# A change to a kernel

A Trainium2 kernel in Tile. Each change is traced through the code before it is run; then its result is given, and at the end why.

## The inputs

From the reference program:

~~~python
D_MODEL = 1024
BATCH = 1
SEQ = 256
DEPTH = 1
GRID_W = 64
D_MIX = D_MODEL
HEAD_DIM = 64
N_Q_HEADS = 8
N_KV_HEADS = 2
GQA_GROUP = N_Q_HEADS // N_KV_HEADS
ATTN_W = N_Q_HEADS * HEAD_DIM
KV_W = N_KV_HEADS * HEAD_DIM
LRU_W = D_MIX - ATTN_W
LRU_BLOCKS = 8
LRU_BW = LRU_W // LRU_BLOCKS
LRU_C = 8.0
CONV_W = 4
CONV_PAD_L = 2
ROPE_THETA = 10000.0
ROPE_HALF = HEAD_DIM // 2
Q_BLOCK = 128
N_EXPERTS = 32
TOP_K = 4
D_FF = D_MODEL
SWIGLU_ALPHA = 1.702
SWIGLU_LIMIT = 7.0
MOE_BLOCK = 256
NORM_EPS = 1e-5
IN_W = ATTN_W + 2 * KV_W + 2 * LRU_W
kernel_name = 'hybrid_attn_rglru_moe_encoder'
_drawn_inputs = setup_inputs
def setup_inputs(seed: int = 0) -> dict:
    key = jax.random.key(seed)
    ks = jax.random.split(key, 32)
    f32 = jnp.float32
    L = DEPTH
    def nrm(k, shape, fan_in):
        return jax.random.normal(k, shape, f32) * (fan_in ** -0.5)
    def gain(k, shape):
        return 1.0 + 0.05 * jax.random.normal(k, shape, f32)
    def bias(k, shape, s=0.01):
        return s * jax.random.normal(k, shape, f32)
    u = jax.random.uniform(ks[10], (L, 2, LRU_W), f32, minval=0.9, maxval=0.999)
    sgm = u ** (1.0 / LRU_C)
    lru_lam = jnp.log(sgm) - jnp.log1p(-sgm)
    return {
        'x': jax.random.normal(ks[0], (BATCH, SEQ, D_MODEL), f32),
        'norm1_g': gain(ks[1], (L, D_MODEL)),
        'w_in': nrm(ks[2], (L, D_MODEL, IN_W), D_MODEL),
        'q_norm_g': gain(ks[3], (L, HEAD_DIM)),
        'k_norm_g': gain(ks[4], (L, HEAD_DIM)),
        'conv_w': nrm(ks[5], (L, CONV_W, LRU_W), CONV_W),
        'conv_b': bias(ks[6], (L, LRU_W)),
        'lru_wa': nrm(ks[7], (L, 2, LRU_BLOCKS, LRU_BW, LRU_BW), LRU_BW),
        'lru_ba': bias(ks[8], (L, 2, LRU_W), 0.1),
        'lru_wi': nrm(ks[9], (L, 2, LRU_BLOCKS, LRU_BW, LRU_BW), LRU_BW),
        'lru_bi': bias(ks[11], (L, 2, LRU_W), 0.1),
        'lru_lam': lru_lam,
        'attn_out_g': gain(ks[12], (L, ATTN_W)),
        'lru_out_g': gain(ks[13], (L, LRU_W)),
        'w_out': nrm(ks[14], (L, D_MIX, D_MODEL), D_MIX),
        'norm2_g': gain(ks[15], (L, D_MODEL)),
        'w_router': nrm(ks[16], (L, D_MODEL, N_EXPERTS), D_MODEL),
        'b_router': bias(ks[17], (L, N_EXPERTS)),
        'w_gate': nrm(ks[18], (L, N_EXPERTS, D_MODEL, D_FF), D_MODEL),
        'b_gate': bias(ks[19], (L, N_EXPERTS, D_FF)),
        'w_up': nrm(ks[20], (L, N_EXPERTS, D_MODEL, D_FF), D_MODEL),
        'b_up': bias(ks[21], (L, N_EXPERTS, D_FF)),
        'w_down': nrm(ks[22], (L, N_EXPERTS, D_FF, D_MODEL), D_FF),
        'b_down': bias(ks[23], (L, N_EXPERTS, D_MODEL)),
        'final_g': gain(ks[24], (D_MODEL,)),
    }
def setup_inputs(seed=0):
    import zlib
    import numpy as np
    out = dict(_drawn_inputs(seed))
    spreads = {}
    factors = {'b_gate': 8.0, 'b_up': 23.963, 'b_down': 8.0}
    for name, (base, spread) in spreads.items():
        noise = np.random.default_rng([zlib.crc32(name.encode()), seed]).standard_normal(out[name].shape)
        drawn = base * np.exp(spread * noise) if base else spread * noise
        out[name] = __import__('jax').numpy.asarray(drawn.astype(out[name].dtype))
    for name, factor in factors.items():
        out[name] = (out[name] * factor).astype(out[name].dtype)
    return out
~~~

## The kernel

This version passes the check below.

~~~python
import math
from contextlib import ExitStack
import numpy as np
import concourse.bass as bass
import concourse.tile as tile
from concourse import mybir
from concourse.masks import make_identity
F32 = mybir.dt.float32
BF = mybir.dt.bfloat16
I32 = mybir.dt.int32
AF = mybir.ActivationFunctionType
OP = mybir.AluOpType
AX = mybir.AxisListType
PSUM = bass.MemoryType.PSUM
ET = mybir.EngineType
D = 1024
T = 256
NT = T // 128
KC = D // 128
NH = 8
NKV = 2
HD = 64
LW = 512
LC = LW // 128
E = 32
TOPK = 4
FF = 1024
IN_W = 1792
GRID_W = 64
RING = 19
LIMIT = 7.0
ALPHA = 1.702
def rope_table():
    m = HD // 4
    inv = np.float32(10000.0) ** (-np.arange(m, dtype=np.float32) / np.float32(m))
    tok = np.arange(T)
    pos = np.stack([tok // GRID_W, tok % GRID_W], 1).astype(np.float32)
    ang = (pos[:, :, None] * inv[None, None, :].astype(np.float32)).astype(np.float32)
    cs = np.stack([np.cos(ang), np.sin(ang)], 1).astype(np.float32)
    return np.ascontiguousarray(np.repeat(cs[:, :, :, None, :], 2, axis=3).reshape(T, 2, HD))
def bc(ap, shape):
    return ap.to_broadcast(shape)
def body(ctx, tc, A, out):
    nc = tc.nc
    V, S, G, PE = nc.vector, nc.scalar, nc.gpsimd, nc.tensor
    ring = ctx.enter_context(tc.tile_pool(name="ring", bufs=RING))
    cst = ctx.enter_context(tc.tile_pool(name="cst", bufs=1))
    ctx.enter_context(tc.manual_schedule())
    def slot(shape, dt=F32):
        return ring.tile(shape, dt, name="w", tag="w")
    x1 = slot([128, NT, D])
    x_d = A["x"][0].rearrange("(t p) d -> p t d", p=128)
    for t in range(NT):
        nc.sync.dma_start(x1[:, t, :], x_d[:, t, :])
    w_in_d = A["w_in"][0].rearrange("(k p) n -> p k n", p=128)
    wi = {}
    for i in (3, 4, 0, 1, 2, 5, 6):
        wi[i] = slot([128, KC, 256])
        nc.sync.dma_start(wi[i], w_in_d[:, :, i * 256:(i + 1) * 256])
    rows = [("conv_w", 16), ("conv_b", 4), ("lru_ba", 8), ("lru_bi", 8), ("lru_lam", 8),
            ("norm2_g", 8), ("attn_out_g", 4), ("lru_out_g", 4)]
    n1row = cst.tile([KC, 128], F32, name="n1row")
    nc.scalar.dma_start(n1row, A["norm1_g"][0].rearrange("(n p) -> n p", p=128))
    n1 = cst.tile([128, KC], F32, name="n1")
    prow = cst.tile([128, 128], F32, name="prow")
    G.memset(prow, 0.0)
    off = {}
    r0 = 0
    for nm, n in rows:
        a = A[nm][0]
        src = a.rearrange("(n p) -> n p", p=128) if len(a.shape) == 1 else a.rearrange("j (n p) -> (j n) p", p=128)
        nc.scalar.dma_start(prow[r0:r0 + n, :], src)
        off[nm] = r0
        r0 += n
    wr = cst.tile([128, KC, E], F32, name="wr")
    br = cst.tile([128, E], F32, name="br")
    xn2 = cst.tile([128, NT, D], F32, name="xn2")
    b3 = cst.tile([96, 2, FF], BF, name="b3")
    ident = cst.tile([128, 128], F32, name="ident")
    make_identity(nc, ident)
    magic = cst.tile([128, 20], I32, name="magic")
    V.memset(magic, 0x5F3759DF)
    ones = cst.tile([128, 128], F32, name="ones")
    V.memset(ones, 1.0)
    upper = cst.tile([128, 128], F32, name="upper")
    iota = cst.tile([128, 4, 64], F32, name="iota")
    emask = cst.tile([96, E], BF, name="emask")
    e4 = cst.tile([128, E], F32, name="e4")
    def late_constants():
        G.memset(upper, 1.0)
        G.affine_select(out=upper, in_=upper, pattern=[[1, 128]], compare_op=OP.is_gt, fill=0.0,
                        base=0, channel_multiplier=-1)
        G.iota(iota, pattern=[[1, 256]], base=1, channel_multiplier=0, allow_small_or_imprecise_dtypes=True)
        G.tensor_tensor(e4, ident[:, 0:32], ident[:, 32:64], OP.add)
        G.tensor_tensor(e4, e4, ident[:, 64:96], OP.add)
        G.tensor_copy(emask, e4[0:96])
        G.tensor_tensor(e4, e4, ident[:, 96:128], OP.add)
        nc.gpsimd.dma_start(wr, A["w_router"][0].rearrange("(k p) e -> p k e", p=128))
        nc.gpsimd.dma_start(br, A["b_router"].to_broadcast([128, E]))
    pos = cst.tile([128, NT, E], F32, name="pos")
    gates = cst.tile([128, NT, E], F32, name="gates")
    cnti = cst.tile([1, E], I32, name="cnti")
    prm = cst.tile([128, 128], F32, name="prm")
    def pcol(nm, i=0):
        return prm[:, off[nm] + i: off[nm] + i + 1]
    def pcols(nm, n, i=0):
        return prm[:, off[nm] + i: off[nm] + i + n]
    def rsqrt(pool, ss, n, scale, eps):
        v = pool.tile([128, n], F32, name=f"rs_v{n}")
        y = pool.tile([128, n], F32, name=f"rs_y{n}", bufs=4 if n < 20 else 1)
        q = pool.tile([128, n], F32, name=f"rs_q{n}")
        V.tensor_scalar(v, ss, scale, eps, op0=OP.mult, op1=OP.add)
        yi = y.bitcast(I32)
        V.tensor_scalar(yi, v.bitcast(I32), 1, None, op0=OP.logical_shift_right)
        V.tensor_tensor(yi, magic[:, :n], yi, OP.subtract)
        for _ in range(3):
            V.tensor_tensor(q, y, y, OP.mult)
            V.scalar_tensor_tensor(q, q, -0.5, v, op0=OP.mult, op1=OP.mult)
            V.scalar_tensor_tensor(y, q, 1.5, y, op0=OP.add, op1=OP.mult)
        return y
    w_out_d = A["w_out"][0].rearrange("(c k p) n -> c p k n", k=2, p=128)
    srcs = [A[n][0].rearrange("e (c k p) n -> e c p k n", k=2, p=128) for n in ("w_gate", "w_up", "w_down")]
    plan = [("o", 0, c) for c in (2, 3, 0, 1)] + [(m, e, c) for e in range(E) for m in range(3) for c in range(4)]
    loaded = {}
    def prefetch(n):
        for _ in range(n):
            m, e, c = plan.pop(0)
            s = slot([128, 2, D])
            nc.sync.dma_start(s, w_out_d[c] if m == "o" else srcs[m][e, c])
            loaded[m, e, c] = s
    def weights(m, e):
        while (m, e, 3) not in loaded:
            prefetch(1)
        return [loaded.pop((m, e, c)) for c in range(4)]
    gs = cst.tile([128, NT, 1], F32, name="gs")
    g = locals()
    front(tc, A, g)
    experts(tc, A, out, g)
def front(tc, A, g):
    nc = tc.nc
    V, S, G, PE = nc.vector, nc.scalar, nc.gpsimd, nc.tensor
    cst, slot, x1, wi = g["cst"], g["slot"], g["x1"], g["wi"]
    ident, ones, prm, prow = g["ident"], g["ones"], g["prm"], g["prow"]
    pcol, pcols, off, rsqrt = g["pcol"], g["pcols"], g["off"], g["rsqrt"]
    prefetch, weights = g["prefetch"], g["weights"]
    xn2, wr, br, b3 = g["xn2"], g["wr"], g["br"], g["b3"]
    n1 = g["n1"]
    pos, gates, cnti, upper, e4 = g["pos"], g["gates"], g["cnti"], g["upper"], g["e4"]
    with ExitStack() as ctx:
        fr = ctx.enter_context(tc.tile_pool(name="fr", bufs=1))
        pp = ctx.enter_context(tc.tile_pool(name="pf", bufs=8, space=PSUM))
        def ps(shape, dt=F32):
            return pp.tile(shape, dt, name="ps", tag="ps")
        wg = fr.tile([128, 2, 2, LC, 64], F32, name="wg")
        for kd_, nm in enumerate(("lru_wa", "lru_wi")):
            nc.gpsimd.dma_start(wg[:, kd_], A[nm][0].rearrange("d (c n) i j -> (n i) d c j", n=2))
        rope = fr.tile([128, NT, 2, HD], F32, name="rope")
        nc.gpsimd.dma_start(rope, A["rope"].rearrange("(t p) c d -> p t c d", p=128))
        qkg = fr.tile([128, 2, HD], F32, name="qkg")
        nc.gpsimd.dma_start(qkg[:, 0, :], A["q_norm_g"].to_broadcast([128, HD]))
        nc.gpsimd.dma_start(qkg[:, 1, :], A["k_norm_g"].to_broadcast([128, HD]))
        ss1 = fr.tile([128, NT], F32, name="ss1")
        xT = slot([128, KC, T])
        for t in range(NT):
            S.activation(xn2[:, t, :], x1[:, t, :], AF.Square, accum_out=ss1[:, t:t + 1])
        def x_trans(t):
            r = []
            for kg in range(2):
                p = ps([128, 4, 128])
                for k in range(4):
                    kk = kg * 4 + k
                    PE.transpose(p[:, k, :], x1[:, t, kk * 128:(kk + 1) * 128], ident)
                r.append(p)
            return r
        px = x_trans(0)
        pt = ps([128, KC])
        PE.transpose(pt, g["n1row"], ident[0:KC, 0:KC])
        V.tensor_copy(n1, pt)
        px += x_trans(1)
        for i, p in enumerate(px):
            t, kg = i // 2, i % 2
            V.tensor_tensor(xT[:, kg * 4:kg * 4 + 4, t * 128:(t + 1) * 128], p,
                            bc(n1[:, kg * 4:kg * 4 + 4, None], [128, 4, 128]), OP.mult)
        rstd1 = rsqrt(fr, ss1, NT, 1.0 / D, 1e-5)
        rbc = fr.tile([128, T], F32, name="rbc")
        bl = slot([32, 2, FF])
        nc.gpsimd.dma_start(bl[:, 0, :], A["b_gate"][0])
        nc.gpsimd.dma_start(bl[:, 1, :], A["b_up"][0])
        prefetch(4)
        xu = fr.tile([128, LC, 260], F32, name="xu")
        xc = fr.tile([128, LC, T], F32, name="xc")
        G.memset(xu, 0.0)
        g["late_constants"]()
        def proj_channel(i, h):
            p = ps([128, T])
            for k in range(KC):
                PE.matmul(p, lhsT=wi[i][:, k, h * 128:(h + 1) * 128], rhs=xT[:, k, :],
                          start=k == 0, stop=k == KC - 1)
            return p
        for c in range(LC):
            p = proj_channel(3 + c // 2, c % 2)
            if c == 0:
                pt = ps([128, 128])
                PE.transpose(pt, prow, ident)
                V.tensor_copy(prm, pt)
                pb = ps([128, NT, 128])
                for t in range(NT):
                    PE.matmul(pb[:, t, :], lhsT=bc(rstd1[:, t:t + 1], [128, 128]), rhs=ident, start=True, stop=True)
                S.activation(rbc, pb.rearrange("p a b -> p (a b)"), AF.Copy)
            V.tensor_tensor(xu[:, c, 2:2 + T], p, rbc, OP.mult)
            S.activation(xc[:, c, :], xu[:, c, 0:T], AF.Identity, scale=pcol("conv_w", c),
                         bias=pcol("conv_b", c))
            for j in range(1, 4):
                V.scalar_tensor_tensor(xc[:, c, :], xu[:, c, j:j + T], pcol("conv_w", j * LC + c),
                                       xc[:, c, :], op0=OP.mult, op1=OP.add)
        lam = pcols("lru_lam", 8)
        cc = fr.tile([128, 8], F32, name="cc")
        cch = fr.tile([128, 8], F32, name="cch")
        e1 = fr.tile([128, 8], F32, name="e1")
        e2 = fr.tile([128, 8], F32, name="e2")
        e3 = fr.tile([128, 8], F32, name="e3")
        S.activation(e1, lam, AF.Abs)
        S.activation(e1, e1, AF.Exp, scale=-1.0)
        V.tensor_scalar(e2, e1, 2.0, None, op0=OP.add)
        V.reciprocal(e2, e2)
        V.tensor_tensor(e1, e1, e2, OP.mult)
        V.tensor_tensor(e2, e1, e1, OP.mult)
        V.tensor_scalar(e3, e2, 1.0 / 17, 1.0 / 15, op0=OP.mult, op1=OP.add)
        for n in (13, 11, 9, 7, 5, 3, 1):
            V.tensor_tensor(e3, e3, e2, OP.mult)
            V.tensor_scalar(e3, e3, 1.0 / n, None, op0=OP.add)
        V.scalar_tensor_tensor(e3, e3, -8.0, e1, op0=OP.mult, op1=OP.mult)
        V.tensor_scalar(e2, lam, 0.0, 4.0, op0=OP.min, op1=OP.mult)
        V.tensor_tensor(cc, e3, e2, OP.add)
        V.tensor_scalar(cch, cc, 0.5, None, op0=OP.mult)
        hb = fr.tile([128, 16], F32, name="hb")
        V.tensor_scalar(hb, pcols("lru_ba", 16), 0.5, None, op0=OP.mult)
        tq = fr.tile([128, NT, 2, HD], F32, name="tq")
        G.tensor_scalar(qkg[:, 0, :], qkg[:, 0, :], HD ** -0.5, None, op0=OP.mult)
        for t in range(NT):
            G.tensor_tensor(tq[:, t], rope[:, t], bc(qkg[:, 0:1, :], [128, 2, HD]), OP.mult)
            G.tensor_tensor(rope[:, t], rope[:, t], bc(qkg[:, 1:2, :], [128, 2, HD]), OP.mult)
        tk = rope
        b2 = fr.tile([32, 2, FF], BF, name="b2")
        G.tensor_copy(b3[0:32], bl)
        G.tensor_tensor(bl, bl, b3[0:32], OP.subtract)
        G.tensor_copy(b2, bl)
        G.tensor_tensor(bl, bl, b2, OP.subtract)
        G.tensor_copy(b3[32:64], b2)
        G.tensor_copy(b3[64:96], bl)
        hq = slot([128, NT, 768])
        rr = slot([128, 3, 640])
        def proj_token(i):
            p = ps([128, NT, 256])
            for t in range(NT):
                for k in range(KC):
                    PE.matmul(p[:, t, :], lhsT=xT[:, k, t * 128:(t + 1) * 128], rhs=wi[i][:, k, :],
                              start=k == 0, stop=k == KC - 1)
            return p
        def evac_token(i, p):
            for t in range(NT):
                S.activation(hq[:, t, i * 256:(i + 1) * 256], p[:, t, :], AF.Copy, scale=rstd1[:, t:t + 1])
        def head_ss(lo, n, dst):
            for t in range(NT):
                S.activation(rr[:, 0, t * 256:t * 256 + n * HD], hq[:, t, lo:lo + n * HD], AF.Square)
                V.tensor_reduce(dst[:, t], rr[:, 0, t * 256:t * 256 + n * HD].rearrange("p (h d) -> p h d", d=HD),
                                axis=AX.X, op=OP.add)
        evac_token(2, proj_token(2))
        ssk = fr.tile([128, NT, NKV], F32, name="ssk")
        ssq = fr.tile([128, NT, NH], F32, name="ssq")
        kd = fr.tile([128, NT, NKV, 2, HD], F32, name="kd")
        head_ss(512, NKV, ssk)
        rk = rsqrt(fr, ssk.rearrange("p a b -> p (a b)"), NT * NKV, 1.0 / HD, 1e-6)
        for t in range(NT):
            kh = hq[:, t, 512:640].rearrange("p (h d) -> p h d", d=HD)
            V.tensor_tensor(kh, kh, bc(rk[:, t * 2:t * 2 + 2, None], [128, 2, HD]), OP.mult)
            a, b = rr[:, 1, 0:128], rr[:, 2, 0:128]
            for x_, u in ((a, 0), (b, 1)):
                V.tensor_tensor(x_.rearrange("p (h d) -> p h d", d=HD), kh, bc(tk[:, t, u:u + 1, :], [128, 2, HD]),
                                OP.mult)
            a4 = a.rearrange("p (h a f i) -> p h a f i", h=2, f=2, i=16)
            b4 = b.rearrange("p (h a f i) -> p h a f i", h=2, f=2, i=16)
            for u in range(2):
                o4 = kd[:, t, :, u].rearrange("p h (a f i) -> p h a f i", f=2, i=16)
                V.tensor_tensor(o4[..., 0, :], a4[..., 0, :], b4[..., 1, :], OP.subtract)
                V.tensor_tensor(o4[..., 1, :], a4[..., 1, :], b4[..., 0, :], OP.add)
        TH = slot([128, 2, LC, T])
        TI = slot([128, 2, LC, T])
        AA = slot([128, 2, LC, T])
        for c in range(LC):
            for d in range(2):
                p = ps([128, 2, T])
                for kd_ in range(2):
                    for n in range(2):
                        sl = slice(n * 64, n * 64 + 64)
                        PE.matmul(p[sl, kd_, :], lhsT=wg[sl, kd_, d, c, :], rhs=xc[sl, c, :], start=True, stop=True)
                j = d * LC + c
                S.activation(TH[:, d, c, :], p[:, 0, :], AF.Tanh, scale=0.5, bias=hb[:, j:j + 1])
                S.activation(TI[:, d, c, :], p[:, 1, :], AF.Tanh, scale=0.5, bias=hb[:, 8 + j:9 + j])
                S.activation(AA[:, d, c, :], TH[:, d, c, :], AF.Exp, scale=cc[:, j:j + 1], bias=cc[:, j:j + 1])
                S.activation(TH[:, d, c, :], TH[:, d, c, :], AF.Tanh, scale=cch[:, j:j + 1], bias=cch[:, j:j + 1])
        S.activation(TH, TH, AF.Sqrt, scale=-1.0)
        for d in range(2):
            V.scalar_tensor_tensor(TI[:, d], TI[:, d], 1.0, xc, op0=OP.add, op1=OP.mult)
        def rope_q(i):
            lo = i * 256
            for t in range(NT):
                src = hq[:, t, lo:lo + 256].rearrange("p (h d) -> p h d", d=HD)
                a, b = rr[:, 1, 0:256], rr[:, 2, 0:256]
                for x_, u in ((a, 0), (b, 1)):
                    V.tensor_tensor(x_.rearrange("p (h d) -> p h d", d=HD), src,
                                    bc(tq[:, t, u:u + 1, :], [128, 4, HD]), OP.mult)
                a4 = a.rearrange("p (g f i) -> p g f i", f=2, i=16)
                b4 = b.rearrange("p (g f i) -> p g f i", f=2, i=16)
                o4 = hq[:, t, lo:lo + 256].rearrange("p (g f i) -> p g f i", f=2, i=16)
                V.tensor_tensor(o4[:, :, 0, :], a4[:, :, 0, :], b4[:, :, 1, :], OP.subtract)
                V.tensor_tensor(o4[:, :, 1, :], a4[:, :, 1, :], b4[:, :, 0, :], OP.add)
        for i in range(2):
            evac_token(i, proj_token(i))
            head_ss(i * 256, 4, ssq[:, :, i * 4:i * 4 + 4])
            rope_q(i)
        rq = rsqrt(fr, ssq.rearrange("p a b -> p (a b)"), NT * NH, 1.0 / HD, 1e-6)
        prefetch(2)
        gg = slot([128, 2, LC, T])
        gx, gt = gg[:, 0], gg[:, 1]
        def gate_proj(h):
            cs = slice(2 * h, 2 * h + 2)
            for c in range(2 * h, 2 * h + 2):
                p = proj_channel(5 + h, c % 2)
                V.tensor_tensor(gx[:, c, :], p, rbc, OP.mult)
            S.activation(gt[:, cs], gx[:, cs], AF.Square)
            V.tensor_scalar(gt[:, cs], gt[:, cs], 0.044715, 1.0, op0=OP.mult, op1=OP.add)
            V.tensor_tensor(gt[:, cs], gt[:, cs], gx[:, cs], OP.mult)
            S.activation(gt[:, cs], gt[:, cs], AF.Tanh, scale=math.sqrt(2.0 / math.pi))
        qT = fr.tile([128, 4, T], F32, name="qT")
        kT = fr.tile([128, NKV, T], F32, name="kT")
        def k_trans():
            p = ps([128, NKV, NT, 128])
            for v in range(NKV):
                for t in range(NT):
                    PE.transpose(p[:, v, t, :], kd[:, t, v].rearrange("p u d -> p (u d)"), ident)
            S.activation(kT.rearrange("p a b -> p (a b)"), p.rearrange("p v a b -> p (v a b)"), AF.Copy)
        def q_trans(t):
            p = ps([128, 4, 128])
            for j in range(4):
                PE.transpose(p[:, j, :], hq[:, t, j * 128:(j + 1) * 128], ident)
            S.activation(qT[:, :, t * 128:(t + 1) * 128], p, AF.Copy)
        at = fr.tile([128, LC, 128], F32, name="at")
        mx = fr.tile([128, NT, 8], F32, name="mx")
        sm = fr.tile([128, NT, 8], F32, name="sm")
        ssa = fr.tile([128, NT], F32, name="ssa")
        mT = slot([128, KC, T])
        pso = {}
        def scores(t, v):
            pv = [ps([128, 2, T]) for _ in range(2)]
            for jj in range(2):
                for u in range(2):
                    sl = slice(u * 64, u * 64 + 64)
                    PE.matmul(pv[u][:, jj, :], lhsT=qT[sl, 2 * v + jj, t * 128:(t + 1) * 128],
                              rhs=kT[sl, v, :], start=True, stop=True)
            for u in range(2):
                V.tensor_reduce(mx[:, t, 4 * v + u:4 * v + u + 3:2], pv[u], axis=AX.X, op=OP.max)
            hs = slice(4 * v, 4 * v + 4)
            f = rq[:, t * 8 + 4 * v:t * 8 + 4 * v + 4]
            V.scalar_tensor_tensor(mx[:, t, hs], mx[:, t, hs], -1.0, f, op0=OP.mult, op1=OP.mult)
            pb = slot([128, 2, 4, T])
            for h in range(4):
                hh = 4 * v + h
                S.activation(pb[:, 0, h, :], pv[h % 2][:, h // 2, :], AF.Exp, scale=f[:, h:h + 1],
                             bias=mx[:, t, hh:hh + 1], accum_out=sm[:, t, hh:hh + 1])
            return pb
        def normalize(t, v, pb):
            hs = slice(4 * v, 4 * v + 4)
            V.reciprocal(sm[:, t, hs], sm[:, t, hs])
            for h in range(4):
                V.tensor_scalar(pb[:, 0, h, :], pb[:, 0, h, :], sm[:, t, 4 * v + h:4 * v + h + 1], None, op0=OP.mult)
        def p_trans(pb):
            pr = pb[:, 0]
            pT = pb[:, 1].rearrange("p h (kc q) -> p h kc q", kc=2)
            for hh in range(2):
                p = ps([128, 2, 2, 128])
                for h2 in range(2):
                    for kc in range(2):
                        PE.transpose(p[:, h2, kc, :], pr[:, hh * 2 + h2, kc * 128:(kc + 1) * 128], ident)
                if hh == 0:
                    V.tensor_copy(pT[:, 0:2], p)
                else:
                    S.activation(pT[:, 2:4], p, AF.Copy)
        def attend(t, v, pb):
            if t not in pso:
                pso[t] = ps([128, 4, 128])
            po = pso[t]
            pT = pb[:, 1].rearrange("p h (kc q) -> p h kc q", kc=2)
            for c in range(2):
                for kc in range(2):
                    for h2 in range(2):
                        PE.matmul(po[h2 * 64:h2 * 64 + 64, 2 * v + c, :],
                                  lhsT=hq[:, kc, 640 + v * 64:640 + v * 64 + 64],
                                  rhs=pT[:, c * 2 + h2, kc, :], start=kc == 0, stop=kc == 1)
        def attend_end(t):
            po = pso[t]
            V.tensor_tensor(mT[:, 0:4, t * 128:(t + 1) * 128], po,
                            bc(pcols("attn_out_g", 4)[:, :, None], [128, 4, 128]), OP.mult)
            S.activation(at, po, AF.Square)
            at1 = fr.tile([128, 128], F32, name="at1")
            V.tensor_reduce(at1, at.rearrange("p c q -> p q c"), axis=AX.X, op=OP.add)
            return at1
        def attend_ss(t, at1):
            p = ps([128, 1])
            PE.matmul(p, lhsT=at1, rhs=ones[:, 0:1], start=True, stop=True)
            V.tensor_copy(ssa[:, t:t + 1], p)
        k_trans()
        gate_proj(0)
        q_trans(0)
        pb00 = scores(0, 0)
        pb01 = scores(0, 1)
        q_trans(1)
        gate_proj(1)
        normalize(0, 0, pb00)
        normalize(0, 1, pb01)
        for d in range(2):
            V.scalar_tensor_tensor(TH[:, d], AA[:, d], 1.0, TH[:, d], op0=OP.add, op1=OP.mult)
            V.tensor_tensor(TI[:, d], TI[:, d], TH[:, d], OP.mult)
        p_trans(pb00)
        p_trans(pb01)
        for c in range(LC):
            V.tensor_tensor_scan(TH[:, 0, c, :], AA[:, 0, c, :], TI[:, 0, c, :], 0.0, op0=OP.mult, op1=OP.add)
            V.tensor_tensor_scan(TH[:, 1, c, ::-1], AA[:, 1, c, ::-1], TI[:, 1, c, ::-1], 0.0,
                                 op0=OP.mult, op1=OP.add)
        attend(0, 0, pb00)
        attend(0, 1, pb01)
        pb10 = scores(1, 0)
        pb11 = scores(1, 1)
        V.tensor_tensor(TH[:, 0], TH[:, 0], TH[:, 1], OP.add)
        V.scalar_tensor_tensor(gx, gt, 1.0, gx, op0=OP.add, op1=OP.mult)
        V.scalar_tensor_tensor(gx, TH[:, 0], 0.25, gx, op0=OP.mult, op1=OP.mult)
        for c in range(LC):
            S.activation(mT[:, LC + c, :], gx[:, c, :], AF.Copy, scale=pcol("lru_out_g", c))
        S.activation(gt, gx, AF.Square)
        normalize(1, 0, pb10)
        normalize(1, 1, pb11)
        at0 = attend_end(0)
        gs1 = fr.tile([128, T], F32, name="gs1")
        V.tensor_reduce(gs1, gt.rearrange("p c q -> p q c"), axis=AX.X, op=OP.add)
        wo = weights("o", 0)
        ssl = fr.tile([128, NT], F32, name="ssl")
        def out_proj(half, t, d):
            p = ps([128, 512])
            for k in range(4):
                kk = half * 4 + k
                PE.matmul(p, lhsT=mT[:, kk, t * 128:(t + 1) * 128],
                          rhs=wo[kk // 2][:, kk % 2, d * 512:(d + 1) * 512], start=k == 0, stop=k == 3)
            return p
        def out_add(p, rs, t, d):
            xs = x1[:, t, d * 512:(d + 1) * 512]
            V.scalar_tensor_tensor(xs, p, rs[:, t:t + 1], xs, op0=OP.mult, op1=OP.add)
        pl0 = [out_proj(1, 0, d) for d in range(2)]
        pl_ = ps([128, NT])
        for t in range(NT):
            PE.matmul(pl_[:, t:t + 1], lhsT=gs1[:, t * 128:(t + 1) * 128], rhs=ones[:, 0:1], start=True, stop=True)
        V.tensor_copy(ssl, pl_)
        rml = rsqrt(fr, ssl, NT, 1.0 / LW, 1e-5)
        for d in range(2):
            out_add(pl0[d], rml, 0, d)
        attend_ss(0, at0)
        p_trans(pb10)
        p_trans(pb11)
        p = out_proj(1, 1, 0)
        out_add(p, rml, 1, 0)
        attend(1, 0, pb10)
        attend(1, 1, pb11)
        at1 = attend_end(1)
        p = out_proj(1, 1, 1)
        out_add(p, rml, 1, 1)
        attend_ss(1, at1)
        rma = rsqrt(fr, ssa, NT, 1.0 / LW, 1e-5)
        ss2 = fr.tile([128, NT, 2], F32, name="ss2")
        x2T = slot([128, KC, T])
        rstd2 = [None, None]
        def x2_sq(t, d):
            S.activation(xn2[:, t, d * 512:(d + 1) * 512], x1[:, t, d * 512:(d + 1) * 512], AF.Square,
                         accum_out=ss2[:, t, d:d + 1])
        def x2_trans(t, kg):
            p = ps([128, 4, 128])
            for k in range(4):
                kk = kg * 4 + k
                PE.transpose(p[:, k, :], x1[:, t, kk * 128:(kk + 1) * 128], ident)
            return p
        def x2_evac(p, t, kg):
            V.tensor_tensor(x2T[:, kg * 4:kg * 4 + 4, t * 128:(t + 1) * 128], p,
                            bc(pcols("norm2_g", 4, kg * 4)[:, :, None], [128, 4, 128]), OP.mult)
        def x2_rstd(t):
            V.tensor_tensor(ss2[:, t, 0:1], ss2[:, t, 0:1], ss2[:, t, 1:2], OP.add)
            rstd2[t] = rsqrt(fr, ss2[:, t, 0:1], 1, 1.0 / D, 1e-5)
        pa = {}
        for t in range(NT):
            for d in range(2):
                p = out_proj(0, t, d)
                out_add(p, rma, t, d)
                x2_sq(t, d)
                if t == 1 and d == 0:
                    for kg in range(2):
                        x2_evac(x2_trans(0, kg), 0, kg)
                    x2_rstd(0)
                    S.activation(xn2[:, 0, :], x1[:, 0, :], AF.Copy, scale=rstd2[0])
                if t == 1:
                    pa[d] = x2_trans(1, d) if d == 0 else None
        pa[1] = x2_trans(1, 1)
        x2_evac(pa[0], 1, 0)
        for k in range(4):
            S.activation(x2T[:, 4 + k, 128:256], pa[1][:, k, :], AF.Copy, scale=pcol("norm2_g", 4 + k))
        x2_rstd(1)
        plt = ps([128, T])
        for kk in range(2):
            for q in range(4):
                k = kk * 4 + q
                PE.matmul(plt[q * 32:(q + 1) * 32, :], lhsT=wr[:, k, :], rhs=x2T[:, k, :],
                          start=kk == 0, stop=kk == 1)
        lgT = fr.tile([128, T], F32, name="lgT")
        S.activation(lgT, plt, AF.Copy)
        pl = ps([128, NT, E])
        for t in range(NT):
            PE.matmul(pl[:, t, :], lhsT=lgT[:, t * 128:(t + 1) * 128], rhs=e4, start=True, stop=True)
        S.activation(xn2[:, 1, :], x1[:, 1, :], AF.Copy, scale=rstd2[1])
        lg = fr.tile([128, NT, E], F32, name="lg")
        m8 = fr.tile([128, NT, 8], F32, name="m8")
        for t in range(NT):
            V.scalar_tensor_tensor(lg[:, t], pl[:, t], rstd2[t], br, op0=OP.mult, op1=OP.add)
            V.max(out=m8[:, t], in_=lg[:, t])
        sel = fr.tile([128, NT, E], F32, name="sel")
        eq = fr.tile([128, NT, E], F32, name="eq")
        pre = fr.tile([128, NT, E], F32, name="pre")
        need = fr.tile([128, NT, 1], F32, name="need")
        thr = bc(m8[:, :, TOPK - 1:TOPK], [128, NT, E])
        V.tensor_tensor(sel, lg, thr, OP.is_gt)
        V.tensor_tensor(eq, lg, thr, OP.is_equal)
        V.tensor_reduce(need, sel, axis=AX.X, op=OP.add)
        for t in range(NT):
            V.tensor_tensor_scan(pre[:, t], ones[:, 0:E], eq[:, t], 0.0, op0=OP.mult, op1=OP.add)
        V.tensor_tensor(pre, pre, bc(need, [128, NT, E]), OP.add)
        V.scalar_tensor_tensor(eq, pre, float(TOPK), eq, op0=OP.is_le, op1=OP.mult)
        V.tensor_tensor(sel, sel, eq, OP.add)
        pk = ps([128, NT, E])
        PE.matmul(pk[:, 0], lhsT=upper, rhs=sel[:, 0], start=True, stop=True)
        PE.matmul(pk[:, 1], lhsT=ones, rhs=sel[:, 0], start=True, stop=False)
        PE.matmul(pk[:, 1], lhsT=upper, rhs=sel[:, 1], start=False, stop=True)
        pc = ps([1, E])
        for t in range(NT):
            PE.matmul(pc, lhsT=ones[:, 0:1], rhs=sel[:, t], start=t == 0, stop=t == NT - 1)
        V.scalar_tensor_tensor(pos, pk, 1.0, sel, op0=OP.add, op1=OP.mult)
        V.tensor_copy(cnti, pc)
        nm = fr.tile([128, NT, 1], F32, name="nm")
        G.tensor_scalar(nm, m8[:, :, 0:1], -1.0, None, op0=OP.mult)
        for t in range(NT):
            S.activation(gates[:, t], lg[:, t], AF.Exp, bias=nm[:, t, :])
        G.tensor_tensor(gates, gates, sel, OP.mult)
def experts(tc, A, out, g):
    nc = tc.nc
    V, S, G, PE = nc.vector, nc.scalar, nc.gpsimd, nc.tensor
    slot, x1, xn2, pos, gates = g["slot"], g["x1"], g["xn2"], g["pos"], g["gates"]
    ident, ones, iota, emask, b3, cnti = g["ident"], g["ones"], g["iota"], g["emask"], g["b3"], g["cnti"]
    pcols, rsqrt, weights = g["pcols"], g["rsqrt"], g["weights"]
    with ExitStack() as ctx:
        wk = ctx.enter_context(tc.tile_pool(name="wk", bufs=1))
        pa = ctx.enter_context(tc.tile_pool(name="pa", bufs=1, space=PSUM))
        pp = ctx.enter_context(tc.tile_pool(name="pe", bufs=4, space=PSUM))
        def ps(shape):
            return pp.tile(shape, F32, name="pse", tag="pse")
        acc = [[pa.tile([128, 512], F32, name=f"acc{t}{d}") for d in range(2)] for t in range(NT)]
        xo = [wk.tile([128, KC, 64], F32, name=f"xo{b}") for b in range(3)]
        go = [wk.tile([128, 512], F32, name=f"go{b}") for b in range(3)]
        gTo = wk.tile([128, NT, 128], F32, name="gTo")
        Y = [wk.tile([128, 512], F32, name=f"Y{d}") for d in range(2)]
        n2 = bc(pcols("norm2_g", KC).rearrange("p (h c) -> p c h", h=2)[:, :, :, None], [128, 4, 2, 64])
        def select(e, b):
            sl = wk.tile([128, NT, 64], F32, name="sl", bufs=2)
            V.tensor_tensor(sl, bc(iota[:, b:b + 1, :], [128, NT, 64]),
                            bc(pos[:, :, e:e + 1], [128, NT, 64]), OP.is_equal)
            return sl
        def gather(sl, dst):
            p = ps([128, 512])
            for t in range(NT):
                for h in range(2):
                    PE.matmul(p[h * 64:h * 64 + 64, :], lhsT=sl[:, t, :], rhs=xn2[:, t, h * 512:(h + 1) * 512],
                              start=t == 0, stop=t == NT - 1)
            xr = wk.tile([128, 512], F32, name="xr")
            S.activation(xr, p, AF.Copy)
            p = ps([128, 4, 2, 64])
            for c in range(4):
                PE.transpose(p[:, c].rearrange("p a b -> p (a b)"), xr[:, c * 128:(c + 1) * 128], ident)
            V.tensor_tensor(dst.rearrange("p (h c) s -> p c h s", h=2), p, n2, OP.mult)
        def ffn1(w, xT, e, which):
            p = ps([128, 512])
            for h in range(2):
                PE.matmul(p[h * 64:h * 64 + 64, :], lhsT=bc(emask[:, e:e + 1], [96, 64]),
                          rhs=b3[:, which, h * 512:(h + 1) * 512], start=True, stop=False)
            for k in range(KC):
                for h in range(2):
                    PE.matmul(p[h * 64:h * 64 + 64, :], lhsT=xT[:, k, :],
                              rhs=w[k // 2][:, k % 2, h * 512:(h + 1) * 512], start=False, stop=k == KC - 1)
            return p
        def act_gate(p, gp):
            sg = wk.tile([128, 512], F32, name="sg")
            V.tensor_scalar(gp, p, LIMIT, None, op0=OP.min)
            S.activation(sg, gp, AF.Sigmoid, scale=ALPHA)
            V.tensor_tensor(gp, gp, sg, OP.mult)
        def act_up(p, gp):
            u = wk.tile([128, 512], F32, name="sg")
            V.tensor_scalar(u, p, LIMIT, -LIMIT, op0=OP.min, op1=OP.max)
            V.scalar_tensor_tensor(gp, u, 1.0, gp, op0=OP.add, op1=OP.mult)
        def h_trans(h, hT):
            p = ps([128, 4, 128])
            for c in range(4):
                PE.transpose(p[:, c, :], h[:, c * 128:(c + 1) * 128], ident)
            S.activation(hT, p.rearrange("p a b -> p (a b)"), AF.Copy)
        def ffn2(w, hT, flip):
            p = ps([128, 512])
            for j in range(KC):
                hf, c = j // 4, j % 4
                for q in range(2):
                    d = q ^ flip
                    PE.matmul(p[q * 64:q * 64 + 64, :], lhsT=hT[:, c * 128 + hf * 64:c * 128 + hf * 64 + 64],
                              rhs=w[j // 2][:, j % 2, d * 512:(d + 1) * 512], start=j == 0, stop=j == KC - 1)
            return p
        def overflow(cnt, fn, b=1):
            with tc.If(cnt > 64 * b, preferred_fallthrough_block=False):
                fn(b)
                if b < 3:
                    overflow(cnt, fn, b + 1)
        def prepare(e, then=None):
            sl = select(e, 0)
            if then:
                then()
            xT = wk.tile([128, KC, 64], F32, name="xT", bufs=2)
            gather(sl, xT)
            if e % 2 == 0:
                gd = wk.tile([128, NT, 2, 2, 64], F32, name="gd")
                st["gd"] = gd
            gd = st["gd"]
            for d in range(2):
                G.tensor_tensor(gd[:, :, d, (e % 2) ^ d, :], sl, bc(gates[:, :, e:e + 1], [128, NT, 64]), OP.mult)
            return xT
        def pair_weights():
            gd = st["gd"]
            p = ps([128, NT, 2, 128])
            for t in range(NT):
                for d in range(2):
                    PE.transpose(p[:, t, d, :], gd[:, t, d].rearrange("p a b -> p (a b)"), ident)
            gT = wk.tile([128, NT, 2, 128], F32, name="gT")
            S.activation(gT, p, AF.Copy)
            return gT
        def open_acc():
            for t in range(NT):
                for d in range(2):
                    PE.matmul(acc[t][d], lhsT=ident, rhs=x1[:, t, d * 512:(d + 1) * 512], start=True, stop=False)
        def add_b_down():
            bd = slot([E, D])
            nc.gpsimd.dma_start(bd, A["b_down"][0])
            gts = wk.tile([E, NT, 128], F32, name="gts")
            p = ps([E, NT, 128])
            for t in range(NT):
                PE.transpose(p[:, t, :], gates[:, t, :], ident)
            V.tensor_copy(gts, p)
            for t in range(NT):
                for d in range(2):
                    PE.matmul(acc[t][d], lhsT=gts[:, t, :], rhs=bd[:, d * 512:(d + 1) * 512], start=False, stop=False)
        st = {}
        gs = g["gs"]
        def gate_norm():
            V.tensor_reduce(gs, gates, axis=AX.X, op=OP.add)
            V.reciprocal(gs, gs)
            V.tensor_tensor(gates, gates, bc(gs, [128, NT, E]), OP.mult)
        nxt = prepare(0, gate_norm)
        for e in range(E):
            xT = nxt
            wg, wu, wd = weights(0, e), weights(1, e), weights(2, e)
            cnt = nc.values_load(cnti[:, e:e + 1], engines=(ET.PE, ET.DVE, ET.Activation), min_val=0, max_val=T)
            gp = wk.tile([128, 512], F32, name="gp")
            act_gate(ffn1(wg, xT, e, 0), gp)
            act_up(ffn1(wu, xT, e, 1), gp)
            if e % 2 == 1:
                gT = pair_weights()
            if e + 1 < E:
                nxt = prepare(e + 1)
            def ov_in(b):
                gather(select(e, b), xo[b - 1])
                act_gate(ffn1(wg, xo[b - 1], e, 0), go[b - 1])
                act_up(ffn1(wu, xo[b - 1], e, 1), go[b - 1])
                h_trans(go[b - 1], go[b - 1])
            overflow(cnt, ov_in)
            if e == 0:
                open_acc()
            if e == 2:
                add_b_down()
            hT = wk.tile([128, 512], F32, name="hT")
            h_trans(gp, hT)
            py = ffn2(wd, hT, e % 2)
            for q in range(2):
                S.activation(Y[q ^ (e % 2)][q * 64:q * 64 + 64, :], py[q * 64:q * 64 + 64, :], AF.Copy)
            def ov_out(b):
                sl = select(e, b)
                gdo = wk.tile([128, NT, 2, 64], F32, name="gdo")
                for u in range(2):
                    V.tensor_tensor(gdo[:, :, u, :], sl, bc(gates[:, :, e:e + 1], [128, NT, 64]), OP.mult)
                p = ps([128, NT, 128])
                for t in range(NT):
                    PE.transpose(p[:, t, :], gdo[:, t].rearrange("p a b -> p (a b)"), ident)
                S.activation(gTo, p, AF.Copy)
                S.activation(go[b - 1], ffn2(wd, go[b - 1], 0), AF.Copy)
                for t in range(NT):
                    for d in range(2):
                        hs = slice(d * 64, d * 64 + 64)
                        PE.matmul(acc[t][d], lhsT=gTo[hs, t, :], rhs=go[b - 1][hs, :], start=False, stop=False)
            overflow(cnt, ov_out)
            if e % 2 == 1:
                for t in range(NT):
                    for d in range(2):
                        PE.matmul(acc[t][d], lhsT=gT[:, t, d, :], rhs=Y[d], start=False, stop=e == E - 1)
            if e == E - 2:
                fg1 = slot([1, D])
                nc.scalar.dma_start(fg1, A["final_g"].rearrange("(a d) -> a d", a=1))
                fg = slot([128, 2, 512])
                for d in range(2):
                    p = ps([128, 512])
                    PE.matmul(p, lhsT=ones[0:1, :], rhs=fg1[:, d * 512:(d + 1) * 512], start=True, stop=True)
                    V.tensor_copy(fg[:, d, :], p)
        ssf = wk.tile([128, NT, 2], F32, name="ssf")
        o_d = out[0].rearrange("(t p) d -> t p d", p=128)
        for t in range(NT):
            for d in range(2):
                S.activation(xn2[:, t, d * 512:(d + 1) * 512], acc[t][d], AF.Square, accum_out=ssf[:, t, d:d + 1])
            V.tensor_tensor(ssf[:, t, 0:1], ssf[:, t, 0:1], ssf[:, t, 1:2], OP.add)
            rf = rsqrt(wk, ssf[:, t, 0:1], 1, 1.0 / D, 1e-5)
            for d in range(2):
                V.scalar_tensor_tensor(xn2[:, t, d * 512:(d + 1) * 512], acc[t][d], rf, fg[:, d, :],
                                       op0=OP.mult, op1=OP.mult)
            nc.sync.dma_start(o_d[t], xn2[:, t, :])
_INS = ["x", "norm1_g", "w_in", "q_norm_g", "k_norm_g", "conv_w", "conv_b", "lru_wa", "lru_ba", "lru_wi",
        "lru_bi", "lru_lam", "attn_out_g", "lru_out_g", "w_out", "norm2_g", "w_router", "b_router", "w_gate",
        "b_gate", "w_up", "b_up", "w_down", "b_down", "final_g"]
def build(tc, A, out):
    with ExitStack() as ctx:
        body(ctx, tc, A, out)
def kernel(**inputs):
    import concourse.bacc as _bacc
    from concourse.bass_utils import run_bass_kernel_spmd as _run
    nc = _bacc.Bacc("TRN2", target_bir_lowering=False, num_devices=1)
    arrays, A = {}, {}
    src = {n: inputs[n] for n in _INS}
    src["rope"] = rope_table()
    for name, a in src.items():
        a = np.ascontiguousarray(a)
        arrays[f"in_{name}_dram"] = a
        A[name] = nc.dram_tensor(f"in_{name}_dram", a.shape, mybir.dt.from_np(a.dtype), kind="ExternalInput").ap()
    out = nc.dram_tensor("out_0_dram", (1, T, D), F32, kind="ExternalOutput").ap()
    with tile.TileContext(nc) as tc:
        build(tc, A, out)
    r = _run(nc, [arrays], core_ids=[0])
    return r.results[0]["out_0_dram"]
~~~

## The check

Each version is built for the chip and then run in the instruction-level simulator with its race detector on. The run must end, and the outputs must be finite and agree with the reference within bounds. A version can fail by a data race, a semaphore race, a deadlock, NaN or inf, wrong values, a read of memory that it has not written, or a refusal by the build. The simulator fills memory that was never written with NaN and refuses most reads of bytes that still belong to an earlier tile. Tile gives a tile its slot at its first write; tiles of one tag take their slots in the order in which the code first writes them, while other ready work may be reordered; a deadlock over slots is found when the kernel is built. The race detector takes semaphore waits and drains, with what follows from them, as order. Queue order serves between TensorE's matmuls and transposes, except in the row-tile case below; on another engine it does not order a compute instruction's write after an earlier compute instruction's read, whatever the distance. It also counts as data races, when nothing orders them, two engines on one PSUM bank and 32-partition quadrant, reads included; two matmuls from different row tiles of one tiling mode into one bank and quadrant; and two Pool instructions in which different Q7 cores both read or both write the same 16 partitions, the cores being counted from each operand's start partition. A wait on an engine's compute instruction covers its earlier compute instructions. Most reads of SBUF or PSUM bytes last written under another tensor's name are refused, padding included.

## Change 1, to the kernel above

~~~diff
--- before.py
+++ after.py
@@ -572,12 +572,13 @@
         gTo = wk.tile([128, NT, 128], F32, name="gTo")
         Y = [wk.tile([128, 512], F32, name=f"Y{d}") for d in range(2)]
         n2 = bc(pcols("norm2_g", KC).rearrange("p (h c) -> p c h", h=2)[:, :, :, None], [128, 4, 2, 64])
+        slo = wk.tile([128, NT, 64], F32, name="slo")
         def select(e, b):
-            sl = wk.tile([128, NT, 64], F32, name="sl", bufs=2)
+            sl = slo if b else wk.tile([128, NT, 64], F32, name="sl")
             V.tensor_tensor(sl, bc(iota[:, b:b + 1, :], [128, NT, 64]),
                             bc(pos[:, :, e:e + 1], [128, NT, 64]), OP.is_equal)
             return sl
-        def gather(sl, dst):
+        def gather(sl):
             p = ps([128, 512])
             for t in range(NT):
                 for h in range(2):
@@ -585,6 +586,8 @@
                               start=t == 0, stop=t == NT - 1)
             xr = wk.tile([128, 512], F32, name="xr")
             S.activation(xr, p, AF.Copy)
+            return xr
+        def gather_trans(xr, dst):
             p = ps([128, 4, 2, 64])
             for c in range(4):
                 PE.transpose(p[:, c].rearrange("p a b -> p (a b)"), xr[:, c * 128:(c + 1) * 128], ident)
@@ -627,19 +630,11 @@
                 fn(b)
                 if b < 3:
                     overflow(cnt, fn, b + 1)
-        def prepare(e, then=None):
-            sl = select(e, 0)
-            if then:
-                then()
-            xT = wk.tile([128, KC, 64], F32, name="xT", bufs=2)
-            gather(sl, xT)
+        def combine(e, sl):
             if e % 2 == 0:
-                gd = wk.tile([128, NT, 2, 2, 64], F32, name="gd")
-                st["gd"] = gd
-            gd = st["gd"]
+                st["gd"] = wk.tile([128, NT, 2, 2, 64], F32, name="gd")
             for d in range(2):
-                G.tensor_tensor(gd[:, :, d, (e % 2) ^ d, :], sl, bc(gates[:, :, e:e + 1], [128, NT, 64]), OP.mult)
-            return xT
+                G.tensor_tensor(st["gd"][:, :, d, (e % 2) ^ d, :], sl, bc(gates[:, :, e:e + 1], [128, NT, 64]), OP.mult)
         def pair_weights():
             gd = st["gd"]
             p = ps([128, NT, 2, 128])
@@ -654,9 +649,9 @@
                 for d in range(2):
                     PE.matmul(acc[t][d], lhsT=ident, rhs=x1[:, t, d * 512:(d + 1) * 512], start=True, stop=False)
         def add_b_down():
-            bd = slot([E, D])
+            bs = slot([E, D + T])
+            bd, gts = bs[:, 0:D], bs[:, D:].rearrange("p (t q) -> p t q", t=NT)
             nc.gpsimd.dma_start(bd, A["b_down"][0])
-            gts = wk.tile([E, NT, 128], F32, name="gts")
             p = ps([E, NT, 128])
             for t in range(NT):
                 PE.transpose(p[:, t, :], gates[:, t, :], ident)
@@ -670,34 +665,22 @@
             V.tensor_reduce(gs, gates, axis=AX.X, op=OP.add)
             V.reciprocal(gs, gs)
             V.tensor_tensor(gates, gates, bc(gs, [128, NT, E]), OP.mult)
-        nxt = prepare(0, gate_norm)
-        for e in range(E):
-            xT = nxt
-            wg, wu, wd = weights(0, e), weights(1, e), weights(2, e)
-            cnt = nc.values_load(cnti[:, e:e + 1], engines=(ET.PE, ET.DVE, ET.Activation), min_val=0, max_val=T)
-            gp = wk.tile([128, 512], F32, name="gp")
-            act_gate(ffn1(wg, xT, e, 0), gp)
-            act_up(ffn1(wu, xT, e, 1), gp)
-            if e % 2 == 1:
-                gT = pair_weights()
-            if e + 1 < E:
-                nxt = prepare(e + 1)
-            def ov_in(b):
-                gather(select(e, b), xo[b - 1])
+        def pair_scatter(gT, last):
+            for t in range(NT):
+                for d in range(2):
+                    PE.matmul(acc[t][d], lhsT=gT[:, t, d, :], rhs=Y[d], start=False, stop=last)
+        def ov_gate(e, wg):
+            def fn(b):
+                gather_trans(gather(select(e, b)), xo[b - 1])
                 act_gate(ffn1(wg, xo[b - 1], e, 0), go[b - 1])
+            return fn
+        def ov_up(e, wu):
+            def fn(b):
                 act_up(ffn1(wu, xo[b - 1], e, 1), go[b - 1])
                 h_trans(go[b - 1], go[b - 1])
-            overflow(cnt, ov_in)
-            if e == 0:
-                open_acc()
-            if e == 2:
-                add_b_down()
-            hT = wk.tile([128, 512], F32, name="hT")
-            h_trans(gp, hT)
-            py = ffn2(wd, hT, e % 2)
-            for q in range(2):
-                S.activation(Y[q ^ (e % 2)][q * 64:q * 64 + 64, :], py[q * 64:q * 64 + 64, :], AF.Copy)
-            def ov_out(b):
+            return fn
+        def ov_out(e, wd):
+            def fn(b):
                 sl = select(e, b)
                 gdo = wk.tile([128, NT, 2, 64], F32, name="gdo")
                 for u in range(2):
@@ -711,11 +694,53 @@
                     for d in range(2):
                         hs = slice(d * 64, d * 64 + 64)
                         PE.matmul(acc[t][d], lhsT=gTo[hs, t, :], rhs=go[b - 1][hs, :], start=False, stop=False)
-            overflow(cnt, ov_out)
+            return fn
+        sl = select(0, 0)
+        gate_norm()
+        xT = wk.tile([128, KC, 64], F32, name="xT", bufs=2)
+        gather_trans(gather(sl), xT)
+        combine(0, sl)
+        late = None
+        for e in range(E):
+            last = e == E - 1
+            wg, wu, wd = weights(0, e), weights(1, e), weights(2, e)
+            cnt = nc.values_load(cnti[:, e:e + 1], engines=(ET.PE, ET.DVE, ET.Activation), min_val=0, max_val=T)
+            gp = wk.tile([128, 512], F32, name="gp")
+            if not last:
+                sl = select(e + 1, 0)
+            pg = ffn1(wg, xT, e, 0)
+            if late:
+                overflow(*late)
+            act_gate(pg, gp)
+            if e == 0:
+                overflow(cnt, ov_gate(e, wg))
+            act_up(ffn1(wu, xT, e, 1), gp)
+            if not last:
+                xr = gather(sl)
+                combine(e + 1, sl)
+            hT = wk.tile([128, 512], F32, name="hT")
+            h_trans(gp, hT)
+            if not last:
+                xT = wk.tile([128, KC, 64], F32, name="xT", bufs=2)
+                gather_trans(xr, xT)
+            if e == 0:
+                overflow(cnt, ov_up(e, wu))
+                open_acc()
+            else:
+                def ov_in(b, e=e, wg=wg, wu=wu):
+                    ov_gate(e, wg)(b)
+                    ov_up(e, wu)(b)
+                overflow(cnt, ov_in)
             if e % 2 == 1:
-                for t in range(NT):
-                    for d in range(2):
-                        PE.matmul(acc[t][d], lhsT=gT[:, t, d, :], rhs=Y[d], start=False, stop=e == E - 1)
+                gT = pair_weights()
+            elif e > 0:
+                pair_scatter(gT, False)
+            if e == 2:
+                add_b_down()
+            py = ffn2(wd, hT, e % 2)
+            for q in range(2):
+                S.activation(Y[q ^ (e % 2)][q * 64:q * 64 + 64, :], py[q * 64:q * 64 + 64, :], AF.Copy)
+            late = (cnt, ov_out(e, wd))
             if e == E - 2:
                 fg1 = slot([1, D])
                 nc.scalar.dma_start(fg1, A["final_g"].rearrange("(a d) -> a d", a=1))
@@ -724,6 +749,8 @@
                     p = ps([128, 512])
                     PE.matmul(p, lhsT=ones[0:1, :], rhs=fg1[:, d * 512:(d + 1) * 512], start=True, stop=True)
                     V.tensor_copy(fg[:, d, :], p)
+        overflow(*late)
+        pair_scatter(gT, True)
         ssf = wk.tile([128, NT, 2], F32, name="ssf")
         o_d = out[0].rearrange("(t p) d -> t p d", p=128)
         for t in range(NT):
~~~

### Trace

1. The diff, in order.
   - `select`: tag `sl` goes from two buffers to one. `slo` is a fixed tile for b>0.
   - `gather` is split into `gather` (returns `xr`) and `gather_trans`.
   - `prepare` goes. `combine(e, sl)` makes `gd` on even e and writes two of its four blocks.
   - `gts` moves into the ring slot `bs`, [32, 1280].
   - `pair_scatter`, `ov_gate`, `ov_up` and `ov_out` become helpers. `xT`, `xr` and `combine(e+1)` move inside the loop.
   - `late` carries the overflow output of e into trip e+1. `pair_weights` moves after `combine(e+1, sl)`, and `pair_scatter` into the next even trip or the tail.

2. Tag `sl`, one buffer. Could `select(e+1, 0)` overwrite a tile still needed? `sl` for expert e was read by `gather` and `combine(e, sl)` in trip e-1, both emitted before the new first write. Tile releases the slot after those accessors. The overflow paths no longer use the tag, because `slo if b` takes b = 1..3. `slo` is written on DVE and fully read within each branch body, and Tile adds the waits on its readers. Closed.

3. `xr`, one buffer. In trip 0, `overflow(cnt, ov_gate(...))` finishes its own `xr` before `xr = gather(sl)` is emitted. In trips e>0 the sequence is `gather`, `h_trans`, `gather_trans(xr, xT)`, then `ov_in`, so no second `xr` is first written between the outer write and its read. `xT` has two buffers: trip e reads the old one in both `ffn1` calls, and the new one is written after them. Good.

4. Ring slot for `bs`: 1280 fp32 make 5120 B per partition, against the 8192 B of a [128, 2, 1024] slot. `bd` is columns 0:1024. `gts` is columns 1024:1280, viewed as (2, 128). The DMA writes the first and `V.tensor_copy(gts, p)` the second, before the four matmuls. Nothing else is read. Legal.

5. Ring count with `late`. In trip e+1, `wd` of e is still live (4 slots) while `weights` takes 12: 16. `x1` is live only until `open_acc` in trip 0. In trip 31, `fg` and possibly `fg1` join: 12+4+2 = 18, within 19. In trip 1, 16 slots suffice too. No slot cycle arises from this.

6. PSUM: four `acc` banks plus four `pse` banks. `pg` stays live across `overflow(*late)`. Each late body takes one tile for the transposes and one for `ffn2`, each released after its ScalarE evacuation. Three banks remain beside `pg`, and slots come from a free pool, so this does not starve. `pg` is filled before the branch and read by `act_gate` after it. Closed.

7. `gp` and `hT`. `gp` is written by `act_gate` after the late branch. The previous `gp` was consumed by `h_trans(gp, hT)`, and the previous `hT` by `ffn2`. `go[b-1]` of expert e must survive until the late branch in trip e+1. That trip's `ov_in` comes after `overflow(*late)`, so it survives. For e = 0, `late` is None at the start and `ov_gate`/`ov_up` run in one trip. Closed.

8. `gd` is the next moved read. Question: does `pair_weights` in an odd trip still see the tile of the pair (e-1, e)? The lines:
   - `if e % 2 == 0: st["gd"] = wk.tile([128, NT, 2, 2, 64], F32, name="gd")`
   - `G.tensor_tensor(st["gd"][:, :, d, (e % 2) ^ d, :], sl, ...)`
   - `gd = st["gd"]` at the head of `pair_weights`.

   By hand:
   - Before the loop, `combine(0)` creates tile gd#1 and writes blocks (d=0, 0) and (d=1, 1).
   - Trip 0: `combine(1)` writes blocks (0, 1) and (1, 0) of gd#1. It is now complete.
   - Trip 1: `xr = gather(sl)` and `combine(e + 1, sl)` with argument 2. 2 % 2 == 0, so `st["gd"]` becomes a new tile gd#2, in the same single slot, and only (0, 0) and (1, 1) are written. Later in the same trip, `if e % 2 == 1: gT = pair_weights()` fetches gd#2.

9. What is read there: `PE.transpose(p[:, t, d, :], gd[:, t, d].rearrange("p a b -> p (a b)"), ident)` takes all 128 columns for each t, d. For d=0, columns 64:128 are block (0, 1); for d=1, columns 0:64 are block (1, 0). Neither has been written in gd#2. The missing writes come from `combine(3)` in trip 2, after this read. With one buffer, the bytes were last written by `combine(1)` as part of gd#1, so they belong to an earlier tile. Most such reads are refused.

10. Could anything close it? In the removed code, `gT = pair_weights()` stood before `nxt = prepare(e + 1)`, so the handle was still the old pair's. In the new code nothing saves the old handle: `st["gd"]` is its only holder. Trips 3 through 29 repeat the fault. Only trip 31, where `if not last` skips `combine`, reads a complete tile. No condition on data or counts guards trip 1.

11. Could a slot deadlock come earlier? gd#1 has only the writes of `combine(0)` and `combine(1)` as accessors, no reader, so it is released and gd#2 gets the slot. The build finds no cycle in that. Even without tile ownership, the values would be bad: the (0, 0) and (1, 1) blocks hold experts 2's gates where expert 0's belong.

12. Remaining places. `gT` made in trip 1 is read in trip 2 by `pair_scatter(gT, False)`, before trip 3 rewrites the tile. That call follows `overflow(*late)` for expert 1 and precedes the new `Y` writes, so `Y[0]` and `Y[1]` hold both experts of the pair. `acc` is opened by `open_acc` in trip 0, before any late scatter (first in trip 1). The tail stops the groups with `last=True` after the final late branch. These hold.

13. Weighing: the one fault is steps 8 and 9, certain on every schedule because the wrong Python handle is captured while tracing. It is met at the first `pair_weights`, in trip 1, as a read of half a tile that still belongs to the previous `gd`. Wrong values would follow only if that read were let through. The forecast is a refused read.

Verdict before the run: it reads memory that it has not written, or goes out of bounds (chance of passing: 2 in 100).

### Result

The version deadlocked.

~~~text
DeadlockException: Deadlock detected!
Tile pse_1424 (needed by I-1419, BassTileConditionalBlock from kernel.py::629) is waiting for a slot of tag 'pse' (without tag= or offset=, a tile's tag is its name) of pool 'pe' (bufs=4); only 1 of that tag's slots is held (by pse_1400), but this control-flow block can't start until as many are free as its body uses.
Tile w_1792 (needed by I-1793, InstDMACopy from kernel.py::129) is waiting for a slot of tag 'w' (without tag= or offset=, a tile's tag is its name) of pool 'ring' (bufs=19); all of that tag's slots are held by w_1046, w_1048, w_1050, w_1052, w_1361, w_1363, w_1365, w_1367, w_1369, w_1371, w_1373, w_1375, w_1377, w_1379, w_1381, w_1383, w_1786, w_1788, w_1790.
If the tiles on a line above must be live at the same time, raise bufs= for their tag or give some of them another tag.
  line 783, in kernel: with tile.TileContext(nc) as tc:
~~~

## Trying a fix

`pse_1424` belongs to the conditional block at line 629, `overflow`; `pse_1400` is the one `pse` slot held, likely trip 1's `pg`. `pg = ffn1(wg, xT, e, 0)` precedes `overflow(*late)`, and its reader `act_gate(pg, gp)` follows. Three nested `ov_out` levels write two `pse` tiles each, so the block likely wants all four buffers; step 6 missed this entry demand. It cannot start until `pg` is freed, and `pg`'s reader comes after it. Ring tile `w_1792` follows: of nineteen slots, likely four hold expert 0's `wd`, twelve expert 1's weights, three expert 2's. Reading `pg` before the block frees the bank and keeps that `ffn1` ahead of late output. The other blocks hold no `pse`. Steps 8 and 9's separate `gd` fault needs `pair_weights` before `combine`.

~~~diff
--- before.py
+++ after.py
@@ -710,10 +710,12 @@
                 sl = select(e + 1, 0)
             pg = ffn1(wg, xT, e, 0)
+            act_gate(pg, gp)
             if late:
                 overflow(*late)
-            act_gate(pg, gp)
             if e == 0:
                 overflow(cnt, ov_gate(e, wg))
             act_up(ffn1(wu, xT, e, 1), gp)
+            if e % 2 == 1:
+                gT = pair_weights()
             if not last:
                 xr = gather(sl)
@@ -732,7 +734,5 @@
                     ov_up(e, wu)(b)
                 overflow(cnt, ov_in)
-            if e % 2 == 1:
-                gT = pair_weights()
-            elif e > 0:
+            if e % 2 == 0 and e > 0:
                 pair_scatter(gT, False)
             if e == 2:
~~~

No `pse` tile now crosses a conditional block, so all four buffers can be free at entry, and the late block then releases `wd` to the ring. `pair_weights` reads the completed pair before `combine` replaces `st["gd"]`; the earlier `gT` was used one trip before, so its single slot is free. The ring peaks at 18 of 19 live tiles in trip 31. The remaining risk is a further fault that the deadlock hid, such as one in the longer-lived `cnt`. Chance of passing: 84 in 100.

The patched version passed the check.

The run confirms that the patched version passes, in the simulator and not on a chip. The patch cures the deadlock: the wait is gone once `pg` is read before the block, which bears out that `pse_1400` was `pg` and that the block needed the fourth buffer. The `gd` hunk was not run apart from the other, so the need for it rests on the code in steps 8 to 10. "The ring peaks at 18" does not hold even as trip 31's demand in program order, which is 17, since `fg1` is last read in trip 30; and loads run ahead: the message for the unpatched version shows all 19 slots held. `act_gate` no longer follows the late block. Placing that block before `pg = ffn1(wg, xT, e, 0)` would also keep `pg` from being held when the block starts, giving up `ffn1` ahead; this was not run.

## Why change 1 failed

The rule is in the message: a control-flow block "can't start until as many are free as its body uses". Before the change, `act_gate(ffn1(wg, xT, e, 0), gp)` read its bank at once, so no `pse` tile crossed a block.

A second rule, not the one that stopped the build, is that `pair_weights` takes whatever `st["gd"]` names when it is traced. Before the change it preceded `prepare(e + 1)`, which replaces the handle.

On a chip. The build stops while the instructions are being ordered, so no program exists and nothing reaches a chip.

The trace in hindsight. Step 6 went wrong. It saw that "`pg` stays live across `overflow(*late)`" and closed with "Three banks remain beside `pg`, and slots come from a free pool, so this does not starve". It assumed that the body takes slots one by one and reuses them. Tile schedules an `If` as a discrete unit. Counting the nested body against `bufs=4`, with `act_gate` behind the block, would have raised the doubt.

Step 5 counted 16 live ring slots correctly for a block that runs. It did not ask what holds the expert 0 `wd` tiles if the block never starts. Step 11 looked for a cycle only over `gd`.

Steps 8 to 10 found a real second fault in the code. The build stopped earlier, so that read was never met and step 13 ranked it wrongly. The patched version lacks it, since `pair_weights()` there precedes `combine(e + 1, sl)`.

To carry over. When a conditional block is moved between a tile's write and its last read, count the tiles of that tag over the whole nested body. That many slots, up to the tag's `bufs`, must be free before the block can start, if none of those tiles holds a slot yet. If the tiles held across it leave fewer, a held tile's last read can be put before the block, `bufs` can cover both, or the block can be placed before the held tile's write.
